# A change to a kernel

A Trainium2 kernel in Tile. Each change is traced through the code before it is run; then its result is given, and at the end why.

## The inputs

From the reference program:

~~~python
D_MODEL = 1024
BATCH = 1
SEQ = 256
DEPTH = 1
D_RNN = 1024
RNN_BLOCKS = 16
RNN_BW = D_RNN // RNN_BLOCKS
CONV_W = 4
LRU_C = 8.0
N_HEADS = 16
N_KV = 4
HEAD_DIM = 64
GROUP = N_HEADS // N_KV
WINDOW = 128
BLOCK_Q = 128
Q_DIM = N_HEADS * HEAD_DIM
KV_DIM = N_KV * HEAD_DIM
N_EXPERTS = 32
TOP_K = 4
D_FF = 1024
SWIGLU_LIMIT = 7.0
SWIGLU_ALPHA = 1.702
MOE_BLOCK = 128
EPS = 1e-6
SPLITS = (D_RNN, D_RNN, Q_DIM, KV_DIM, KV_DIM, D_MODEL, D_MODEL)
D_IN = sum(SPLITS)
DEPTH_2 = 2
GRID_W = 64
CTX_LEN = 256
CONV_CH = 512
CONV_WIDTH = 31
N_HEADS_2 = 8
V_DIM = 2 * HEAD_DIM
QK_W = N_HEADS_2 * 2 * HEAD_DIM
ATTN_W = N_HEADS_2 * V_DIM
Q_BLOCK = 128
ROPE_BASE = 10000.0
POOL_CH = 512
POOL_WINDOWS = (2, 4, 8, 16)
POOL_GROUP = POOL_CH // len(POOL_WINDOWS)
N_BRANCH = 3
D_FF_2 = -(-(8 * D_MODEL) // (3 * 256)) * 256
N_MOD = 6
COL_A = 0
COL_Q = COL_A + 2 * CONV_CH
COL_K = COL_Q + QK_W
COL_V = COL_K + QK_W
COL_P = COL_V + ATTN_W
COL_G = COL_P + POOL_CH
def setup_inputs(seed=0):
    out = dict(first_inputs(seed))
    for name, value in second_inputs(seed + 1).items():
        if name != "x":
            out[name + "_2"] = value
    return out
def setup_inputs(seed=0):
    import zlib
    import numpy as np
    out = dict(_drawn_inputs(seed))
    spreads = {}
    factors = {'norm_post_ffn': 3.899,
     'rg_b_a': 8.0,
     'rg_b_x': 8.0,
     'attn_sinks': 4.13,
     'router_b': 3.161,
     'moe_b1': 7.95,
     'moe_b2': 8.0,
     'g_pre_mix_2': 6.784,
     'g_post_mix_2': 7.201,
     'b_gate_2': 8.0,
     'conv_b_2': 8.0,
     'conv_ln_g_2': 8.0,
     'conv_ln_b_2': 8.0,
     'lam_q1_2': 8.0,
     'lam_k1_2': 8.0,
     'lam_q2_2': 4.056,
     'lam_k2_2': 4.667,
     'subln_g_2': 8.0,
     'g_pre_ffn_2': 5.383,
     'g_post_ffn_2': 7.511}
    for name, (base, spread) in spreads.items():
        noise = np.random.default_rng([zlib.crc32(name.encode()), seed]).standard_normal(out[name].shape)
        drawn = base * np.exp(spread * noise) if base else spread * noise
        out[name] = __import__('jax').numpy.asarray(drawn.astype(out[name].dtype))
    for name, factor in factors.items():
        out[name] = (out[name] * factor).astype(out[name].dtype)
    return out
~~~

## The kernel

This version passes the check below. Parts that the changes do not touch are left out, as marked.

~~~python
import math
from contextlib import ExitStack
import numpy as np
import concourse.bass as bass
import concourse.tile as tile
from concourse import mybir
F32 = mybir.dt.float32
F32R = mybir.dt.float32r
BF16 = mybir.dt.bfloat16
I32 = mybir.dt.int32
U32 = mybir.dt.uint32
AF = mybir.ActivationFunctionType
OP = mybir.AluOpType
AX = mybir.AxisListType
PSUM = bass.MemoryType.PSUM
EPS = 1e-6
NE = 32
BLK = 128
QUADS = [[(r + i, 32 * i, 32) for i in range(4)] for r in range(16, 28, 4)]
PAIRS = [[(r, 0, 64), (r + 1, 64, 64)] for r in list(range(2, 16, 2)) + [28]]
MIXED = [[(r, 0, 96), (31 - r, 96, 32)] for r in range(2)]
SETS = QUADS + PAIRS + MIXED
CAPS = [0] * NE
for _s in SETS:
    for _r, _o, _m in _s:
        CAPS[_r] = _m
CREDIT = {1: 0.0, 2: 0.5, 4: 0.4}
NEG = 1e30
HEADS = 16
CONVW = 31
WINS = (2, 4, 8, 16)
RAW = 7
RATIO_C = 0.36
START_B = 3
PRE_B = (2, 0, 9)
PRE_C = (8,)
HOLD = 4
RATIO_A = 1.15
CTX_STEPS = 78
REST = 4
def _fm(w):
    k, n = w.shape
    kt = k // 128
    c = 2048 // kt
    return w.reshape(kt, 128, n // c, c // 128, 128).transpose(2, 1, 3, 0, 4).reshape(n // c, 128, 2048)
def _tm(w):
    k, n = w.shape
    kt = k // 128
    return w.reshape(kt, 128, n // 256, 256).transpose(2, 1, 0, 3).reshape(n // 256, 128, kt * 256)
def _kt(h, l):
    return lambda k: (h[:, k, :], l[:, k, :])
def _consts():
# ... lines 53 to 73 left out
    for w in WINS:
        lo = np.clip(tok - w // 2, 0, 256)
        hi = np.clip(tok + w // 2, 0, 256)
        cinv.append(np.float32(1.0) / (hi - lo).astype(np.float32))
# ... lines 78 to 84 left out
    parts = dict(ident=ident, rank=rank, lower=lower, iota=iota, dist=dist, rot=rot,
                 cos=np.cos(ang), sin=np.sin(ang), cinv=cinv)
    off, o = {}, 0
    for k, v in parts.items():
        off[k] = (o, o + v.shape[1])
        o += v.shape[1]
    return np.ascontiguousarray(np.concatenate(list(parts.values()), axis=1).astype(np.float32)), off
_CST, _COFF = _consts()
def _layout(inputs):
# ... lines 94 to 96 left out
    def add(name, v):
        nonlocal n
        v = v.reshape(-1, 128).T
        cols[name] = (n, n + v.shape[1])
        n += v.shape[1]
        cw.append(v)
# ... lines 103 to 106 left out
    kd = lambda w: np.repeat(w.reshape(w.shape[:-1] + (4, 1, 64)), 2, axis=-2).reshape(w.shape[:-1] + (512,))
# ... lines 108 to 135 left out
    for name, v in (("b_v", b_in[3328:3584]), ("sink", f["attn_sinks"][0]), ("rb", f["router_b"][0]),
# ... lines 137 to 140 left out
        rw.append(v)
# ... lines 142 to 155 left out
    out["w_v1"] = _tm(w[:, 3328:3584])
# ... lines 157 to 183 left out
def drain(gen):
    for _ in gen:
        pass
class _Steps:
    def __init__(self, gen, limit):
        self.gen, self.limit, self.n = gen, limit, 0
# ... lines 190 to 193 left out
            raise StopIteration
        w = next(self.gen)
        self.n += w
        return w
def drive(main, side, ratio):
    acc = 0.0
    for w in main:
        acc += ratio * w
        while acc >= 1.0:
            acc -= 1.0
            if next(side, None) is None:
                acc = 0.0
                break
class _Path:
    def __init__(self, k, dense, score, side):
        self.k, self.dense, self.score, self.side = k, dense, score, side
        self.nd = self.ns = 0
        self.later, self.rate = [], 8
        self.ahead, self.cut, self.slots, self.wins = [], [], [], []
        self.holds, self.chain = [], False
    def psd(self):
        self.nd += 1
        return self.k.bank(self.dense[self.nd % len(self.dense)])
    def pss(self):
        self.ns += 1
        return self.k.bank(self.score[self.ns % len(self.score)])
    def put(self, i, f):
        while len(self.slots) <= i:
            self.slots.append([])
        self.slots[i].append(f)
    def tick(self, n=1):
        for _ in range(min(n, len(self.slots))):
            for f in self.slots.pop(0):
                f()
    def spread(self, n=None):
        for _ in range(len(self.later) if n is None else min(n, len(self.later))):
            self.later.pop(0)()
        for _ in range(min(2, len(self.wins))):
            self.wins.pop(0)()
    def spread_wins(self):
        while self.wins:
            self.wins.pop(0)()
    def pool(self, name, bufs=1):
        return self.k.tc.tile_pool(name=name, bufs=bufs, side=self.side, reuse_waits="tile")
class _Kernel:
    def __init__(self, tc, ctx, A, cols, rows, dbg=None):
        self.tc, self.nc, self.A = tc, tc.nc, A
        self.V, self.S, self.G, self.T = tc.nc.vector, tc.nc.scalar, tc.nc.gpsimd, tc.nc.tensor
        self.coff, self.roff = cols, rows
        self.dbg = dbg
        self.px = _Path(self, ["a"], ["b"], "left")
        self.pc = _Path(self, ["c"], ["c"], "right")
        self.cp = ctx.enter_context(self.px.pool("const"))
        self.rawp = ctx.enter_context(self.px.pool("raw", RAW))
        self.px.raws = self.pc.raws = self.rawp
        self.hlp = ctx.enter_context(self.px.pool("hl", 4))
        self.dp = ctx.enter_context(tc.tile_pool(name="dram", bufs=1, space=bass.MemoryType.DRAM))
        self.pp = ctx.enter_context(tc.tile_pool(name="ps", bufs=1, space=PSUM))
        nc = self.nc
        ncol = A["cols"].shape[1]
        self.cols = self.cp.tile([128, ncol], F32, name="cols")
        nc.sync.dma_start(self.cols, A["cols"])
        self.pw = self.cp.tile([128, 1], F32, name="pw")
        self.V.memset(self.pw, -0.5)
        self.eps = self.cp.tile([128, 1], F32, name="eps")
        self.V.memset(self.eps, EPS)
        self.ident = self.cst(self.cp, "ident")
        self.fill = None
        self.last = ()
        self.px.chain = True
# ... lines 264 to 268 left out
    def col(self, n, i=None):
        a, b = self.coff[n]
        return self.cols[:, a:b] if i is None else self.cols[:, a + i:a + i + 1]
    def row(self, pool, n):
        a, b = self.roff[n]
        t = pool.tile([128, b - a], F32, name="r_" + n)
        self.nc.sync.dma_start(t, self.A["rows"][:, a:b].to_broadcast([128, b - a]))
        return t
    def bank(self, tag):
        return self.pp.tile([128, 512], F32, name="ps_" + tag, tag=tag, bufs=2)
    def pst(self):
        return self.bank("t")
    def prefetch(self, p, srcs):
        p.ahead = [self.load(s) for s in srcs]
    def raw(self, p, src):
        return p.ahead.pop(0) if p.ahead else self.load(src, p.raws)
    def load(self, src, pool=None):
        t = (pool or self.rawp).tile([128, 2048], F32, name="raw", tag="raw")
        r, n = src.shape[-2:]
        self.nc.sync.dma_start(t[:r, :n], src)
        return t
    def split(self, p, src, n=1024):
        h = self.hlp.tile([128, 1024], F32R, name="wh", tag="wh")
        l = self.hlp.tile([128, 1024], F32R, name="wl", tag="wl")
        with ExitStack() as es:
            after = p.holds.pop(0) if p.holds else ()
            for i in after + (self.last if p.chain else ()):
                es.enter_context(self.tc.issue_after(i.ins))
            s = self.S.activation(h[:, :n], src, AF.Copy)
            self.V.tensor_sub(l[:, :n], src, h[:, :n].bitcast(F32))
        if p.chain:
            self.last = (s,)
        return h, l
    def fm(self, p, src, act, kt, use):
        raw = self.raw(p, src)
        nf = 8 // kt
        ps = None
        for half in range(2):
            wh, wl = p.cut.pop(0) if p.cut else self.split(p, raw[:, half * 1024:(half + 1) * 1024])
            for ft in range(nf):
                f = half * nf + ft
                if f % 2 == 0:
                    ps = p.psd().rearrange("p (f t) -> p f t", f=2)
                o = ps[:, f % 2]
                for k in range(kt):
                    w = slice((ft * kt + k) * 128, (ft * kt + k) * 128 + 128)
                    ah, al = act(k)
                    self.T.matmul(o, wh[:, w], ah, start=(k == 0), stop=False)
                    self.T.matmul(o, wh[:, w], al, start=False, stop=False)
                    self.T.matmul(o, wl[:, w], ah, start=False, stop=(k == kt - 1))
                if f % 2 == 1:
                    use(f - 1, ps)
                if kt == 8 or f % 2 == 1:
                    p.tick()
        p.spread(p.rate)
    def tm(self, p, src, act, kt, use):
        raw = self.raw(p, src)
        hv = []
        for k0 in range(0, kt, 4):
            n = min(4, kt - k0)
            hv.append(self.split(p, raw[:, k0 * 256:(k0 + n) * 256], n * 256))
        ps = p.psd().rearrange("p (a n) -> p a n", a=2)
        for t in range(2):
            for k in range(kt):
                wh, wl = hv[k // 4]
                w = slice((k % 4) * 256, (k % 4) * 256 + 256)
                ah, al = act(k)
                ah, al = ah[:, t * 128:(t + 1) * 128], al[:, t * 128:(t + 1) * 128]
                self.T.matmul(ps[:, t], ah, wh[:, w], start=(k == 0), stop=False)
                self.T.matmul(ps[:, t], al, wh[:, w], start=False, stop=False)
                self.T.matmul(ps[:, t], ah, wl[:, w], start=False, stop=(k == kt - 1))
            if t == 1:
                use(ps)
            p.tick()
        p.spread(p.rate)
    def tm2(self, p, srcs, act, kt, use):
        raws = [self.raw(p, src) for src in srcs]
        hv = []
        for raw in raws:
            for k0 in range(0, kt, 4):
                n = min(4, kt - k0)
                hv.append(self.split(p, raw[:, k0 * 256:(k0 + n) * 256], n * 256))
        nh = len(hv) // 2
        for t in range(2):
            ps = p.psd()
            for c in range(2):
                o = ps[:, c * 256:(c + 1) * 256]
                for k in range(kt):
                    wh, wl = hv[c * nh + k // 4]
                    w = slice((k % 4) * 256, (k % 4) * 256 + 256)
                    ah, al = act(k)
                    ah, al = ah[:, t * 128:(t + 1) * 128], al[:, t * 128:(t + 1) * 128]
                    self.T.matmul(o, ah, wh[:, w], start=(k == 0), stop=False)
                    self.T.matmul(o, al, wh[:, w], start=False, stop=False)
                    self.T.matmul(o, ah, wl[:, w], start=False, stop=(k == kt - 1))
# ... lines 364 to 372 left out
    def mod_group(self, st, wsrc, bsrc, post, g, gd, colT, parts, tag="c"):
        ps = self.bank(tag)
        for k in range(8):
            raw = self.load(wsrc[k * 128:(k + 1) * 128, g * 2048:(g + 1) * 2048])
            for j in range(4):
                self.T.matmul(ps[32 * j:32 * j + 32, :], st[:, k, :], raw[:, 512 * j:512 * (j + 1)],
# ... lines 379 to 384 left out
        if g:
            h = slice(64 * g - 64, 64 * g)
# ... lines 387 to 393 left out
        for ct, r in zip(colT, parts):
            self.V.tensor_copy(ct[:, g * 16:(g + 1) * 16].rearrange("p (j b) -> p b j", j=4), pt[:, :, :, r])
        yield 1
    def gain_row(self, pool, gd, j0, r, tag="grow"):
        g = pool.tile([128, 2048 if tag == "raw" else 1024], F32, name="grow", tag=tag, bufs=RAW if tag == "raw" else 1)[:, 0:1024]
        for jj in range(2):
            p = 32 * (j0 + jj) + r
            self.nc.sync.dma_start(g[:, jj * 512:(jj + 1) * 512], gd[p:p + 1, :].to_broadcast([128, 512]))
# ... lines 402 to 406 left out
    def rstd_to(self, r, ss, n, width):
        q = self.V.tensor_scalar(r, ss, 1.0 / width, EPS, op0=OP.mult, op1=OP.add)
        self.G.tensor_tensor(r, r, self.pw.to_broadcast([128, n]), op=OP.pow)
# ... lines 410 to 416 left out
    def transposed(self, pool, x, r, use, tiles=(0, 1)):
        for a in tiles:
# ... lines 419 to 425 left out
    def norm_fm(self, pool, x, r, Ac, Bc, hh, hl, turn=None, tag="nf"):
        fs = []
        def use(a, k, ps):
            f = pool.tile([128, 4, 128], F32, name="nf", tag=tag, bufs=2 if turn is None else 4)
            for kk in range(4):
                i = k + kk
                q = self.S.activation(f[:, kk], ps[:, kk], AF.Identity, bias=Bc[:, i:i + 1], scale=Ac[:, i:i + 1])
                if turn is not None:
                    self.pin(q)
            fs.append((a, k, f))
            if turn is None:
                split()
        def split():
            a, k, f = fs.pop(0)
            t = slice(a * 128, (a + 1) * 128)
            pin = self.pin if turn is not None else lambda i: i
            pin(self.V.tensor_copy(hh[:, k:k + 4, t], f))
            pin(self.V.tensor_sub(hl[:, k:k + 4, t], f, hh[:, k:k + 4, t].bitcast(F32)))
        if turn is None:
# ... lines 445 to 451 left out
    def res_part(self, pool, st, j, y, G, src, a, sl, x, acc=False):
# ... lines 453 to 455 left out
        both = a is None
        d = y[:, :, sl] if both else y[:, a, sl]
        g = G[:, None, sl].to_broadcast([128, 2, n]) if both else G[:, sl]
        if acc:
            self.V.tensor_add(src, d, src)
        tiles = [(0, src[:, 0]), (1, src[:, 1])] if both else [(a, src)]
        for i, s in tiles:
            self.S.activation(jk, s, AF.Square, accum_out=st[:, i, 0, j:j + 1])
        self.V.tensor_mul(d, src, g)
        if x is None:
            return
        for i, _ in tiles:
# ... lines 468 to 470 left out
    def res_end(self, pool, st, nj, y, x, a, ss, nr):
        V = self.V
        n = 3 if ss is not None else 1
# ... lines 474 to 477 left out
        if ss is not None:
# ... lines 479 to 482 left out
        for h in range(2):
            sl = slice(h * 512, (h + 1) * 512)
            self.pin(V.scalar_tensor_tensor(x[:, a, sl], y[:, a, sl], r, x[:, a, sl], op0=OP.mult, op1=OP.add))
    def dump(self, name, ap):
        if self.dbg is not None and name in self.dbg:
            self.nc.sync.dma_start(self.dbg[name], ap)
    def block1(self, x, xT, hook):
        nc, tc, A, V, S, G, T = self.nc, self.tc, self.A, self.V, self.S, self.G, self.T
        p = self.px
        modT = self.modT
        with ExitStack() as es:
            sp = es.enter_context(p.pool("b1"))
            Ac = sp.tile([128, 8], F32, name="Ac")
            V.scalar_tensor_tensor(Ac, modT[:, 8:16], 1.0, self.col("npm"), op0=OP.add, op1=OP.mult)
            esh = es.enter_context(ExitStack())
            hp = esh.enter_context(p.pool("b1h"))
            hh = hp.tile([128, 8, 256], F32R, name="hh")
            hl = hp.tile([128, 8, 256], F32R, name="hl")
            wi = A["w_in1"]
            self.prefetch(p, [wi[12]])
            p.cut = [self.split(p, p.ahead[0][:, i:i + 1024]) for i in (0, 1024)]
            with p.pool("b1n", 4) as np_:
                for k in range(8):
                    f = np_.tile([128, 256], F32, name="nf", tag="nf")
                    S.activation(hh[:, k, :], xT[:, k, :], AF.Identity, bias=modT[:, k:k + 1], scale=Ac[:, k:k + 1])
                    V.tensor_scalar(f, xT[:, k, :], Ac[:, k:k + 1], modT[:, k:k + 1], op0=OP.mult, op1=OP.add)
                    V.tensor_sub(hl[:, k, :], f, hh[:, k, :].bitcast(F32))
            act = _kt(hh, hl)
            lam = self.col("lam")
            e = sp.tile([128, 8], F32, name="spe")
            z = sp.tile([128, 8], F32, name="spz")
            z2 = sp.tile([128, 8], F32, name="spz2")
            q = sp.tile([128, 8], F32, name="spq")
            spl = sp.tile([128, 8], F32, name="spl")
            S.activation(e, lam, AF.Abs)
            S.activation(e, e, AF.Exp, scale=-1.0)
            G.tensor_scalar(z, e, 2.0, None, op0=OP.add)
            V.reciprocal(z, z)
            G.tensor_mul(z, z, e)
            G.tensor_mul(z2, z, z)
            G.memset(q, 1.0 / 19)
# ... lines 524 to 539 left out
            yrh = hp.tile([128, 8, 256], F32R, name="yrh")
            yrl = hp.tile([128, 8, 256], F32R, name="yrl")
            yah = hp.tile([128, 8, 256], F32R, name="yah")
            yal = hp.tile([128, 8, 256], F32R, name="yal")
            with ExitStack() as es1:
                rp = es1.enter_context(p.pool("b1r"))
                tp = es1.enter_context(p.pool("b1rt", 2))
# ... lines 547 to 554 left out
                def xr(ch):
                    def use(_, ps):
# ... lines 557 to 570 left out
                        al = tp.tile([128, 2, 256], F32, name="al", tag="al", bufs=1)
                        th = tp.tile([128, 2, 256], F32, name="th", tag="th", bufs=1)
                        def gates(f):
# ... lines 574 to 579 left out
                            S.activation(al[:, f], tr[:, f], AF.Exp, bias=n4[:, k:k + 1], scale=n4[:, k:k + 1])
                            S.activation(th[:, f], tr[:, f], AF.Tanh, bias=p4[:, k:k + 1], scale=p4[:, k:k + 1])
                        def scan():
# ... lines 583 to 589 left out
                            for f in range(2):
                                V.tensor_tensor_scan(hr[:, k0 + f, :], al[:, f], ti[:, f], 0.0, OP.mult, OP.add)
# ... lines 592 to 595 left out
                def gr(ch):
                    def use(_, ps):
# ... lines 598 to 605 left out
                        S.activation(u, u, AF.Tanh, scale=0.7978845608028654)
                        V.scalar_tensor_tensor(u, u, 1.0, z, op0=OP.add, op1=OP.mult)
                        V.scalar_tensor_tensor(u, u, 0.5, hr[:, k:k + 2, :], op0=OP.mult, op1=OP.mult)
                        S.activation(yrh[:, k:k + 2, :], u, AF.Copy)
                        V.tensor_sub(yrl[:, k:k + 2, :], u, yrh[:, k:k + 2, :].bitcast(F32))
                    self.fm(p, wi[4 + ch], act, 8, use)
                def kk(ch):
                    def use(_, ps):
                        for f in range(2):
                            kv = ch * 2 + f
                            S.activation(kz[:, kv, :], ps[:, f], AF.Identity, bias=self.col("b_k", kv))
                    self.fm(p, wi[12 + ch], act, 8, use)
                def vv():
                    self.tm(p, A["w_v1"][0], act, 8,
                            lambda ps: V.tensor_add(vt, ps, bv[:, None, :].to_broadcast([128, 2, 256])))
                def qq(ch):
                    def use(_, ps):
                        for f in range(2):
                            k = ch * 2 + f
                            qf = tp.tile([128, 256], F32, name="qf", tag="qf")
                            V.tensor_scalar(qf, ps[:, f], self.col("b_q", k), 0.125, op0=OP.add, op1=OP.mult)
                            for i, g in zip(((0, 2, 3), (1, 4, 5))[f], self.heads1(tp, k, qf, kz, vt, yah, yal)):
                                p.put(i, g)
                    self.fm(p, wi[8 + ch], act, 8, use)
                for f, a in ((kk, 0), (xr, 0), (kk, 1), (xr, 1), (vv, None), (xr, 2), (qq, 0), (xr, 3), (qq, 1),
                             (gr, 0), (qq, 2), (gr, 1), (qq, 3), (gr, 2), (gr, 3)):
                    f() if a is None else f(a)
# ... lines 633 to 635 left out
            tp = esh.enter_context(p.pool("b1mt", 2))
# ... lines 637 to 639 left out
            for ch in range(4):
# ... lines 641 to 643 left out
                def gate(b):
                    def use(_, ps):
# ... lines 646 to 648 left out
                        ta.append(t)
                    return use
                def first(_, ps):
                    V.scalar_tensor_tensor(m, ta[0], 1.0, ps, op0=OP.add, op1=OP.mult)
                def second(_, ps):
# ... lines 654 to 660 left out
                self.fm(p, wo[ch], _kt(yrh, yrl), 8, first)
# ... lines 662 to 664 left out
                self.fm(p, wo[4 + ch], _kt(yah, yal), 8, second)
                yield 1
            esh.close()
            mp = es.enter_context(p.pool("b1m"))
# ... lines 669 to 672 left out
            for ch in range(2):
                self.tm(p, A["w_out1"][ch], _kt(mh, ml), 8,
                        lambda ps, ch=ch: self.res_part(mp, st, ch, mix, g1, ps, None, slice(ch * 256, ch * 256 + 256), x))
                yield 1
            def last(a, ps):
                self.res_part(mp, st, 2, mix, g1, ps, a, slice(512, 1024), x)
                self.res_end(mp, st, 3, mix, x, a, self.ssx, self.nrx)
            self.tm2(p, [A["w_out1"][2], A["w_out1"][3]], _kt(mh, ml), 8, last)
            yield 2
        self.dump("x1", x)
    def heads1(self, at, f, qf, kz, vt, yah, yal):
        V, S, T, G = self.V, self.S, self.T, self.G
        kv = f // 2
        s = at.tile([128, 2, 384], F32, name="s1", tag="s1")
        sl = (slice(0, 256), slice(256, 384))
        d = at.tile([128, 2, 2], F32, name="d1", tag="d1")
        pTs = []
        def scores():
            ps2 = [self.px.pss() for _ in range(2)]
            for o, q, n in ((0, 128, 256), (256, 0, 128)):
                for hb, ps in enumerate(ps2):
                    r = slice(64 * hb, 64 * hb + 64)
                    T.matmul(ps[:, o:o + n], qf[r, q:q + 128], kz[r, kv, 0:n], start=True, stop=True, tile_position=(64 * hb, 0))
            for hb, ps in enumerate(ps2):
                h = 2 * f + hb
                V.scalar_tensor_tensor(s[:, hb], self.dist, -(2.0 ** (-8.0 * (h + 1) / HEADS)), ps[:, 0:384],
                                       op0=OP.mult, op1=OP.add)
            m = at.tile([128, 2, 2], F32, name="m1", tag="m1")
            V.reduce_max(m[:, 0], s[:, :, 0:256], axis=AX.X)
            V.reduce_max(m[:, 1], s[:, :, 256:384], axis=AX.X)
            sk = self.sink[:, None, 2 * f:2 * f + 2].to_broadcast([128, 2, 2])
            V.tensor_tensor(m, m, sk, op=OP.max)
            V.tensor_scalar(m, m, -1.0, None, op0=OP.mult)
            ek = at.tile([128, 2, 2], F32, name="ek1", tag="ek1")
            V.tensor_add(ek, m, sk)
            S.activation(ek, ek, AF.Exp)
            for b in range(2):
                for hb in range(2):
                    S.activation(s[:, hb, sl[b]], s[:, hb, sl[b]], AF.Exp, bias=m[:, b, hb:hb + 1],
                                 accum_out=d[:, b, hb:hb + 1])
            V.tensor_add(d, d, ek)
            V.reciprocal(d, d)
        def turned():
            for hb in range(2):
                pt = self.pst()
                for b in range(2):
                    V.tensor_scalar(s[:, hb, sl[b]], s[:, hb, sl[b]], d[:, b, hb:hb + 1], None, op0=OP.mult)
                for i in range(3):
                    T.transpose(pt[:, i * 128:(i + 1) * 128], s[:, hb, i * 128:(i + 1) * 128], self.ident)
                pT = at.tile([128, 384], F32, name="pT1", tag="pT1")
                S.activation(pT, pt[:, 0:384], AF.Copy)
                pTs.append(pT)
        def values():
            py = self.pst()
            for hb, pT in enumerate(pTs):
                o = py[hb * 64:(hb + 1) * 64]
                vs = slice(kv * 64, (kv + 1) * 64)
                T.matmul(o[:, 0:128], vt[:, 0, vs], pT[:, 256:384], start=True, stop=True, tile_position=(0, hb * 64))
                T.matmul(o[:, 128:256], vt[:, 0, vs], pT[:, 0:128], start=True, stop=False, tile_position=(0, hb * 64))
                T.matmul(o[:, 128:256], vt[:, 1, vs], pT[:, 128:256], start=False, stop=True, tile_position=(0, hb * 64))
# ... lines 733 to 735 left out
    def moe(self, x):
        nc, tc, A, V, S, G, T = self.nc, self.tc, self.A, self.V, self.S, self.G, self.T
        modT = self.modT
        p = self.px
        with ExitStack() as es:
            sp = es.enter_context(p.pool("moe"))
# ... lines 742 to 756 left out
            with p.pool("rt") as rp:
# ... lines 758 to 767 left out
                ones = one.to_broadcast([128, 128])
                ps = self.pst()
                for k in range(8):
                    T.matmul(ps[:, 0:NE], B2[:, k:k + 1].to_broadcast([128, 128]), rw[:, k, :], start=(k == 0), stop=(k == 7))
                V.tensor_add(rb, ps[:, 0:NE], rb)
                G.tensor_tensor(rw, rw, A2[:, :, None].to_broadcast([128, 8, NE]), op=OP.mult)
                xT = rp.tile([128, 8, 256], F32, name="xT")
                tops = []
                for a in range(2):
# ... lines 777 to 792 left out
                    V.tensor_tensor(oh, iota[:, None, 0:NE].to_broadcast([128, 4, NE]),
                                    f8[:, 0:4, None].to_broadcast([128, 4, NE]), op=OP.is_equal)
                    V.reduce_sum(mask[:, a], oh.rearrange("p j e -> p e j"), axis=AX.X)
                    tops.append((v8, oh))
                pc = self.pst().rearrange("p (a n) -> p a n", a=4)
                T.matmul(pc[:, 2, 0:NE], ones, mask[:, 0], start=True, stop=False)
                T.matmul(pc[:, 2, 0:NE], ones, mask[:, 1], start=False, stop=True)
                T.matmul(pc[:, 0, 0:NE], low, mask[:, 0], start=True, stop=True)
                T.matmul(pc[:, 1, 0:NE], low, mask[:, 1], start=True, stop=False)
                T.matmul(pc[:, 1, 0:NE], ones, mask[:, 0], start=False, stop=True)
                V.tensor_copy(cnt, pc[:, 2, 0:NE])
# ... lines 804 to 808 left out
                V.scalar_tensor_tensor(tmp, key, kcol[:, 0:1], one.to_broadcast([128, NE]), op0=OP.is_gt, op1=OP.mult,
# ... lines 810 to 813 left out
                V.scalar_tensor_tensor(posm, pc[:, 0:2, 0:NE], 1.0, mask, op0=OP.add, op1=OP.mult)
# ... lines 815 to 818 left out
                T.matmul(pr[:, 0, 0:NE], rk[:, 36:37].to_broadcast([128, 128]), S4, start=True, stop=True)
                T.matmul(pr[:, 1, 0:NE], kcol[:, 2:3].to_broadcast([128, 128]), S4, start=True, stop=True)
# ... lines 821 to 824 left out
                for a, (v8, oh) in enumerate(tops):
# ... lines 826 to 831 left out
                    V.tensor_tensor(oh, oh, v8[:, 0:4, None].to_broadcast([128, 4, NE]), op=OP.mult)
# ... lines 833 to 846 left out
            es2 = ExitStack()
            tp = es2.enter_context(p.pool("moet", 2))
# ... lines 849 to 855 left out
            def prep(rs):
# ... lines 857 to 859 left out
                for rr, o, m in rs:
# ... lines 861 to 864 left out
                    G.tensor_copy(sel[:, :, o:o + m], Sq[:, :, rr:rr + 1].to_broadcast([128, 4, m]))
                xg, ct = self.gather(tp, x, oh, og, A2, B2)
                return rs, xg, b1, sel, ct, acc
            def numbers(rs):
                return [nc.sync.value_load(ids[0:1, r:r + 1], min_val=0, max_val=NE - 1) for r, _, _ in rs]
            def ahead():
                if i == 0:
                    b2.append(self.load(A["b2"]))
                if i + 1 < len(SETS):
                    nxt.append(prep(SETS[i + 1]))
                    nums.append(numbers(SETS[i + 1]))
            nxt = [prep(SETS[0])]
            self.pc.chain = True
            for _ in range(START_B):
                yield 1
            self.prefetch(self.pc, [A["w_in2"][0][ch] for ch in PRE_B])
            self.pc.raws = es2.enter_context(p.pool("rawx"))
            nums = [numbers(SETS[0])]
            b2 = []
            for i in range(len(SETS)):
                yield from self.experts(tp, self.rawp, nums.pop(), *nxt.pop(), mid=ahead,
                                        first=None if i else (gT, b2))
            self.pc.raws = self.rawp
            es2.close()
            self.moe_ctx = es.pop_all()
            self.moe_state = (acc, posm, gate, cnt, iota, b1, A2, B2, nbi, idf, base)
    def moe_rest(self, x, g2):
        nc, tc, A, V, S, G, T = self.nc, self.tc, self.A, self.V, self.S, self.G, self.T
        acc, posm, gate, rem, iota, b1, A2, B2, nbi, idf, base = self.moe_state
        p = self.px
        with self.moe_ctx as es:
            tp = es.enter_context(p.pool("moeo"))
            self.last = ()
            n = nc.values_load(nbi[0:1, 0:1], min_val=0, max_val=2 * NE)
            with tc.For_i(0, n, 1):
# ... lines 900 to 910 left out
                for i, src in enumerate((posm[:, 0], posm[:, 1], base, gate[:, 0], gate[:, 1], idf)):
                    V.tensor_mul(tmp[:, i], one, src)
# ... lines 913 to 928 left out
                V.tensor_scalar(sel, rk[:, 32:36, None].to_broadcast([128, 4, 128]), S4, None, op0=OP.mult)
# ... lines 930 to 935 left out
            for a in range(2):
                for c in range(2):
                    sl = slice(c * 512, (c + 1) * 512)
# ... lines 939 to 941 left out
    def gather(self, tp, x, oh, og, A2, B2):
        V, S, T = self.V, self.S, self.T
        xg = tp.tile([128, 8, 128], F32, name="xg", tag="xg", bufs=1)
        for k in range(0, 8, 4):
            ps = self.pst().rearrange("p (k n) -> p k n", k=4)
            for kk in range(4):
                d = slice((k + kk) * 128, (k + kk + 1) * 128)
# ... lines 949 to 959 left out
    def weights(self, pool, src, es, i):
        nc = self.nc
        def at(e):
            return src[bass.ds(e, 1)].rearrange("a p n -> p (a n)")
        if pool is not self.rawp:
            for j in range(2):
                t = pool.tile([128, 1024], F32, name="raw", tag="raw")
                nc.sync.dma_start(t, at(es[0] * (src.shape[0] // NE) + i)[:, j * 1024:(j + 1) * 1024])
                yield [t]
        elif len(es) < 4:
            ts = []
            for e in es:
                t = pool.tile([128, 2048], F32, name="raw", tag="raw")
                nc.sync.dma_start(t, at(e * (src.shape[0] // NE) + i))
                ts.append(t)
            for j in range(2):
                yield [t[:, j * 1024:(j + 1) * 1024] for t in ts]
        else:
            for j in range(2):
                ts = []
                for k, e in enumerate(es):
                    if k % 2 == 0:
                        t = pool.tile([128, 2048], F32, name="raw", tag="raw")
                    h = t[:, (k % 2) * 1024:(k % 2) * 1024 + 1024]
                    nc.sync.dma_start(h, at(e * (src.shape[0] // NE) + i)[:, j * 1024:(j + 1) * 1024])
                    ts.append(h)
                yield ts
    def experts(self, tp, rawp, es, rs, xg, b1, sel, ct, acc, mid=None, first=None):
        V, S, T, A = self.V, self.S, self.T, self.A
        n = len(es)
        parts = []
        for i, (_, o, m) in enumerate(rs):
            if m == 96:
                parts += [(slice(o, o + 64), i), (slice(o + 64, o + 96), i)]
            else:
                parts.append((slice(o, o + m), i))
        credit = CREDIT[n] if n == 4 else CREDIT[n] / 2
        aT = tp.tile([128, 8, 128], F32, name="aT", tag="aT", bufs=1)
        for hf in range(2):
            pg = self.bank("a")
            pl = self.bank("a")
            for j, ps in enumerate((pg, pl)):
                T.matmul(ps, sel[:, 2 * hf + j], b1, start=True, stop=False)
            k = 0
            for kc in range(4):
                for ws in self.weights(rawp, A["w1"], es, hf * 4 + kc):
                    for ps, o in ((pg, 0), (pl, 512)):
                        for c, i in parts:
                            T.matmul(ps[c], xg[:, k, c], ws[i][:, o:o + 512],
                                     start=False, stop=(k == 7), tile_position=(0, c.start))
                    k += 1
                    if k < 8:
                        yield credit
# ... lines 1013 to 1023 left out
            yield credit
        if mid is not None:
            mid()
        py = [self.bank("b") for _ in range(2)]
        f = 0
        for fc in range(4):
            for ws in self.weights(rawp, A["w2"], es, fc):
                for h in range(2):
                    for c, i in parts:
# ... lines 1033 to 1035 left out
                if f < 8:
                    yield credit
# ... lines 1038 to 1040 left out
        for a in range(2):
            for h in range(2):
                ps = self.pst()
                hs = slice(h * 512, (h + 1) * 512)
                if first is not None:
# ... lines 1046 to 1049 left out
                    continue
                T.matmul(ps, ct[:, a, :], y[:, hs], start=True, stop=True)
                V.tensor_add(acc[:, a, hs], acc[:, a, hs], ps)
        yield credit
    def layer(self, p, l, x, mod, own, end=None):
        nc, tc, A, V, S, G, T = self.nc, self.tc, self.A, self.V, self.S, self.G, self.T
# ... lines 1056 to 1059 left out
        with ExitStack() as es:
            sp = es.enter_context(p.pool(nm))
# ... lines 1062 to 1087 left out
            with ExitStack() as es2:
                hp = es2.enter_context(p.pool(nm + "h"))
                hh = hp.tile([128, 8, 256], F32R, name="hh2")
                hl = hp.tile([128, 8, 256], F32R, name="hl2")
                with p.pool(nm + "n") as np_:
# ... lines 1093 to 1098 left out
                    self.norm_fm(np_, xs, nr, Ax[:, 0], mT[:, 0:8], hh, hl)
# ... lines 1100 to 1105 left out
                y, xs = yield from self.mixer(c, _kt(hh, hl), sp, mod["g"], r, st, x, end1)
            tp = es.enter_context(p.pool(nm + "t"))
# ... lines 1108 to 1114 left out
            elif self.fill is not None:
# ... lines 1116 to 1118 left out
            with p.pool(nm + "f") as fp, ExitStack() as es2:
                hp = es2.enter_context(p.pool(nm + "g"))
                hh = hp.tile([128, 8, 256], F32R, name="hh3")
                hl = hp.tile([128, 8, 256], F32R, name="hl3")
                if own:
                    self.norm_fm(fp, xs, nr, Ax[:, 1], mT[:, 24:32], hh, hl, tag="fs")
                else:
                    with p.pool(nm + "m") as np_:
                        self.norm_fm(np_, xs, nr, Ax[:, 1], mT[:, 24:32], hh, hl,
# ... lines 1128 to 1133 left out
                def end2(a):
                    self.res_end(sp, st, 3, y, xs, a, None if xr is None else ss, nr)
                    if end is not None:
                        for h in range(2):
                            sl = slice(h * 512, (h + 1) * 512)
                            (nc.gpsimd if own else nc.sync).dma_start(end[:, a, sl], xs[:, a, sl])
                yield from self.ffn(c, fp, _kt(hh, hl), es2.close, y, g, st, xr, end2)
        if not own:
            self.dump(f"xl{l}", x)
    def ctx_kv(self, p, l, x, mod):
        A, V, S = self.A, self.V, self.S
        wi = A["w_in2"][l]
        mT = mod["T"][1]
        with p.pool(f"kv{l}") as hp:
            Ax = hp.tile([128, 8], F32, name="Akv")
            V.scalar_tensor_tensor(Ax, mT[:, 8:16], 1.0, self.col(f"gpm{l}"), op0=OP.add, op1=OP.mult)
            hh = hp.tile([128, 8, 256], F32R, name="hh4")
            hl = hp.tile([128, 8, 256], F32R, name="hl4")
            with p.pool(f"kvn{l}") as np_:
# ... lines 1153 to 1157 left out
                self.norm_fm(np_, xs, ss, Ax, mT[:, 0:8], hh, hl)
            yield 1
            act = _kt(hh, hl)
            with p.pool(f"kvs{l}") as kp:
                for ch in range(4):
                    kc = kp.tile([128, 2, 256], F32, name="kc", tag="kc")
                    vc = kp.tile([128, 2, 256], F32, name="vc", tag="vc")
                    self.fm(p, wi[8 + ch], act, 8, lambda _, ps: S.activation(kc, ps, AF.Copy))
                    yield 1
                    self.tm(p, wi[12 + ch], act, 8, lambda ps: S.activation(vc, ps, AF.Copy))
# ... lines 1168 to 1172 left out
    def ffn(self, c, hp, act, done, y, g, st, xr, end):
        A, V, S, T = self.A, self.V, self.S, self.T
        l, p = c["l"], c["p"]
        w1 = A["w_f1"][l]
        for kg, (f0, f1) in enumerate(((0, 8), (8, 16), (16, 22))):
            av = []
            for ch in range(f0 // 2, f1 // 2):
                ah = hp.tile([128, 2, 256], F32R, name="ah", tag="ah", bufs=5)
                al = hp.tile([128, 2, 256], F32R, name="al", tag="al", bufs=5)
                s = hp.tile([128, 2, 256], F32, name="fs", tag="fs", bufs=2)
                def use1(_, ps):
                    S.activation(s, ps, AF.Tanh, scale=0.5)
                    V.scalar_tensor_tensor(s, s, 1.0, ps, op0=OP.add, op1=OP.mult)
                def use2(_, ps):
                    V.tensor_mul(s, s, ps)
                    S.activation(ah, s, AF.Copy, scale=0.5)
                    V.scalar_tensor_tensor(al, s, 0.5, ah.bitcast(F32), op0=OP.mult, op1=OP.subtract)
# ... lines 1190 to 1195 left out
                av.append((ah, al))
# ... lines 1197 to 1199 left out
            for ci in range(4 if kg < 2 else 2):
                def use(ps):
# ... lines 1202 to 1206 left out
                    else:
                        self.res_part(hp, st, ci, y, g, ps, None, slice(ci * 256, ci * 256 + 256), xr, True)
                self.tm(p, wf[ci], act2, f1 - f0, use)
                yield 1
        def last(a, ps):
            self.res_part(hp, st, 2, y, g, ps, a, slice(512, 1024), xr, True)
# ... lines 1213 to 1220 left out
        V, T, G = self.V, self.T, self.G
        ps = self.pst()[:, 0:256]
        T.matmul(ps, self.rot, z, start=True, stop=True)
# ... lines 1224 to 1227 left out
    def mixer(self, c, act, sp, modg, r, st, x, end):
        nc, tc, A, V, S, G, T = self.nc, self.tc, self.A, self.V, self.S, self.G, self.T
# ... lines 1230 to 1234 left out
        with ExitStack() as es:
            cp = es.enter_context(p.pool(nm + "c"))
            es4 = es.enter_context(ExitStack())
            vp = es4.enter_context(p.pool(nm + "v"))
            pp = None if own else es4.enter_context(p.pool(nm + "p"))
            es3 = es.enter_context(ExitStack())
            op = es3.enter_context(p.pool(nm + "o"))
# ... lines 1242 to 1244 left out
            def gate(tp, j, ch, bufs=3):
                def use(_, ps):
# ... lines 1247 to 1252 left out
            with ExitStack() as es2:
                ap = es2.enter_context(p.pool(nm + "a"))
                tp = es2.enter_context(p.pool(nm + "at", 2))
# ... lines 1256 to 1265 left out
                for ch in range(4):
# ... lines 1267 to 1269 left out
                    def usek(_, ps):
# ... lines 1271 to 1279 left out
                    def useq(_, ps):
                        rp = []
                        for f in range(2):
                            q = qz[f]
                            if own:
                                for i in range(2):
                                    rr = slice(64 * i, 64 * i + 64)
                                    S.activation(q[rr, i, :], ps[rr, f], AF.Copy, scale=0.125)
                            else:
                                z = tp.tile([128, 256], F32, name="rz", tag="rz")
                                S.activation(z, ps[:, f], AF.Copy, scale=0.125)
                                rp.append(lambda z=z, q=q: self.rope(tp, z, q))
                        bl, ends = [], []
                        for f in range(2):
                            o.append(op.tile([128, 256], F32, name="o", tag="o", bufs=9))
                            b, e = self.head2(c, tp, f, qz[f], kT[:, f, :], v, nk, o[-1])
                            bl += b
                            ends.append(e)
# ... lines 1298 to 1310 left out
                    self.tm(p, wi[12 + ch], act, 8, usev)
# ... lines 1312 to 1320 left out
                if not own:
                    for ch in range(4):
                        gate(op, 1, ch, 4)
                        if ch == 0:
                            p.spread_wins()
                            for f, _ in mix:
                                f()
                        elif ch == 1:
                            for _, f in mix:
# ... lines 1330 to 1335 left out
            def merge(ch, ps, first=False):
                t = ta.pop(ch)
# ... lines 1338 to 1343 left out
            tp = es3.enter_context(p.pool(nm + "ot"))
            oh = tp.tile([128, 8, 256], F32R, name="oh")
            ol = []
            for k in range(8):
                S.activation(oh[:, k, :], o[k], AF.Copy)
                ol.append(op.tile([128, 256], F32R, name="ol", tag="o", bufs=9))
                V.tensor_sub(ol[k], o[k], oh[:, k, :].bitcast(F32))
            for ch in range(4):
# ... lines 1352 to 1354 left out
                self.fm(p, wy[ch], lambda k: (oh[:, k, :], ol[k]), 8, lambda _, ps, ch=ch: merge(ch, ps, True))
                yield 1
            es3.close()
            with ExitStack() as es2:
                pp = es2.enter_context(p.pool(nm + "q"))
# ... lines 1360 to 1363 left out
                for j, y0, aa in ((2, 6, _kt(ph, pl)), (0, 4, lambda k: (ch_[:, k, :], cl_[k]))):
# ... lines 1365 to 1379 left out
            with p.pool(nm + "mm") as mp:
# ... lines 1381 to 1390 left out
                for ci in range(2):
                    self.tm(p, wo[ci], _kt(mh, ml), 8,
                            lambda ps, ci=ci: self.res_part(mp, st, ci, y, g, ps, None, slice(ci * 256, ci * 256 + 256), xr))
                    yield 1
                def last(a, ps):
                    self.res_part(mp, st, 2, y, g, ps, a, slice(512, 1024), xr)
                    end(a, y)
                self.tm2(p, [wo[2], wo[3]], _kt(mh, ml), 8, last)
                yield 2
        return y, x
    def head2(self, c, tp, f, q, kT, v, nk, of):
        V, S, T = self.V, self.S, self.T
# ... lines 1403 to 1408 left out
        def scores(b):
# ... lines 1410 to 1415 left out
            if nk == 256:
# ... lines 1417 to 1420 left out
                src = [ps[:, 0], ps[:, 1]]
            else:
                src = []
                for i in range(2):
                    src.append(p.pss())
                    h = slice(64 * i, 64 * i + 64)
                    T.matmul(src[i], q[h, b * 128:(b + 1) * 128], kT[h], start=True, stop=True, tile_position=(64 * i, 0))
                for i in range(2):
                    V.tensor_reduce(m[:, i:i + 1], src[i], axis=AX.X, op=OP.max, negate=True)
            for i in range(2):
                S.activation(e[i], src[i], AF.Exp, bias=m[:, i:i + 1], accum_out=d[:, i:i + 1])
# ... lines 1432 to 1466 left out
    def conv2(self, c, i, act, w, cp, tp, gp=None):
        A, V, S, G = self.A, self.V, self.S, self.G
        l, p, cw = c["l"], c["p"], c["cw"]
        wi = A["w_in2"][l]
        ts = (tp if gp is None else gp).tile([128, 2, 256], F32, name="cg", tag="tg", bufs=1 if gp is None else 4)
        def use1(_, ps):
            S.activation(ts, ps, AF.Tanh, scale=0.5)
        def use2(_, ps):
# ... lines 1475 to 1478 left out
            for f in range(2):
                k = i * 2 + f
                wk = cp.tile([128, 256], F32, name="wv", tag="wv", bufs=5)
                w.append(wk)
                S.activation(wk, u[:, f, 0:256], AF.Identity, scale=cw[:, k:k + 1], bias=self.col(f"cb2{l}", k))
                for j in range(1, CONVW):
# ... lines 1485 to 1487 left out
                    p.later.append(tap)
# ... lines 1489 to 1492 left out
    def norm2(self, c, w, wh, cp, pp):
        V, S, T = self.V, self.S, self.T
        l, p, hln = c["l"], c["p"], c["hln"]
        p.spread()
        one = pp.tile([128, 1], F32, name="ones2")
        V.memset(one, 1.0 / 512)
        ones = one.to_broadcast([128, 128])
# ... lines 1500 to 1512 left out
        wl = []
        for k in range(4):
# ... lines 1515 to 1519 left out
            S.activation(wh[:, k, :], t, AF.Copy, scale=0.5)
            wl.append(cp.tile([128, 256], F32R, name="wvl", tag="wv", bufs=5))
            V.scalar_tensor_tensor(wl[k], t, 0.5, wh[:, k, :].bitcast(F32), op0=OP.mult, op1=OP.subtract)
        return wl
    def pool2(self, c, act, cp, tp=None):
        nc, A, V, S, G, T = self.nc, self.A, self.V, self.S, self.G, self.T
# ... lines 1526 to 1530 left out
        wc = self.rawp.tile([128, 2048], F32, name="raw", tag="raw")
# ... lines 1532 to 1536 left out
        for i in range(2):
            def use(_, ps, i=i):
# ... lines 1539 to 1542 left out
                for f in range(2):
# ... lines 1544 to 1546 left out
                    ds.append(d)
# ... lines 1548 to 1558 left out
                    while s < w:
                        p.wins.append(add)
                        s *= 2
                    p.wins.append(mean)
# ... lines 1563 to 1571 left out
    def mods(self, st, l, w, gd, T, parts, gs=(0, 1, 2)):
        for g in gs:
            yield from self.mod_group(st, w, self.A["bmod"][l], self.A["post"][l], g, gd, T, parts)
    def run(self, out):
        nc, A, V = self.nc, self.A, self.V
# ... lines 1577 to 1585 left out
        V.tensor_copy(st1, s1[:, :, None].to_broadcast([128, 8, 32]))
        st2 = cp.tile([128, 8, 32], F32, name="st2")
        s2 = self.silu_cols(cp, self.col("c2"), 8, "s2")
        V.tensor_copy(st2[:, :, 0:16], s2[:, :, None].to_broadcast([128, 8, 16]))
        s3 = self.silu_cols(cp, self.col("cc2"), 8, "s3")
        V.tensor_copy(st2[:, :, 16:32], s3[:, :, None].to_broadcast([128, 8, 16]))
        mods = []
        for l in range(2):
            mods.append(dict(g=dp.tile([128, 512], F32, name=f"mg{l}"),
# ... lines 1595 to 1599 left out
        xT = self.rawp.tile([128, 2048], F32, name="raw", tag="raw").rearrange("p (k t) -> p k t", k=8)
# ... lines 1601 to 1605 left out
        with self.px.pool("modp", 1) as self.modp:
# ... lines 1607 to 1612 left out
            cside = _Steps(self.layer(self.pc, 0, ctx, mods[0], True, end=xcd), CTX_STEPS - REST)
# ... lines 1614 to 1619 left out
        g2 = self.gain_row(self.rawp, self.modg, 2, 0, "raw")
        cside.limit = CTX_STEPS
        self.prefetch(self.pc, [A["w_f2b"][0][i] for i in range(4 - REST, 4)])
# ... lines 1623 to 1625 left out
        def side_c():
            yield from mod_steps(1)
            yield from self.ctx_kv(self.pc, 1, xcd, mods[1])
# ... lines 1629 to 1638 left out
def kernel(**inputs):
# ... lines 1640 to 1643 left out
    A, feed = {}, {}
    for name, a in arrays.items():
        A[name] = nc.dram_tensor(f"in_{name}_dram", a.shape, mybir.dt.from_np(a.dtype), kind="ExternalInput").ap()
# ... lines 1647 to 1652 left out
~~~

## The check

Each version is built for the chip and then run in the instruction-level simulator with its race detector on. The run must end, and the outputs must be finite and agree with the reference within bounds. A version can fail by a data race, a semaphore race, a deadlock, NaN or inf, wrong values, a read of memory that it has not written, or a refusal by the build. The simulator fills memory that was never written with NaN and refuses most reads of bytes that still belong to an earlier tile. Tile gives a tile its slot at its first write; tiles of one tag take their slots in the order in which the code first writes them, while other ready work may be reordered; a deadlock over slots is found when the kernel is built. The race detector takes semaphore waits and drains, with what follows from them, as order. Queue order serves between TensorE's matmuls and transposes, except in the row-tile case below; on another engine it does not order a compute instruction's write after an earlier compute instruction's read, whatever the distance. It also counts as data races, when nothing orders them, two engines on one PSUM bank and 32-partition quadrant, reads included; two matmuls from different row tiles of one tiling mode into one bank and quadrant; and two Pool instructions in which different Q7 cores both read or both write the same 16 partitions, the cores being counted from each operand's start partition. A wait on an engine's compute instruction covers its earlier compute instructions. Most reads of SBUF or PSUM bytes last written under another tensor's name are refused, padding included.

## Change 1, to the kernel above

~~~diff
--- before.py
+++ after.py
@@ -313,6 +313,10 @@
                 for k in range(kt):
                     w = slice((ft * kt + k) * 128, (ft * kt + k) * 128 + 128)
                     ah, al = act(k)
+                    if al is None:
+                        self.T.matmul(o, wl[:, w], ah[:, 0], start=(k == 0), stop=False)
+                        self.T.matmul(o[:, None, :].to_broadcast([128, 2, 256]), wh[:, w], ah, start=False, stop=(k == kt - 1))
+                        continue
                     self.T.matmul(o, wh[:, w], ah, start=(k == 0), stop=False)
                     self.T.matmul(o, wh[:, w], al, start=False, stop=False)
                     self.T.matmul(o, wl[:, w], ah, start=False, stop=(k == kt - 1))
@@ -496,8 +500,8 @@
             V.scalar_tensor_tensor(Ac, modT[:, 8:16], 1.0, self.col("npm"), op0=OP.add, op1=OP.mult)
             esh = es.enter_context(ExitStack())
             hp = esh.enter_context(p.pool("b1h"))
-            hh = hp.tile([128, 8, 256], F32R, name="hh")
-            hl = hp.tile([128, 8, 256], F32R, name="hl")
+            hb = hp.tile([128, 2, 8, 256], F32R, name="hb")
+            hh, hl = hb[:, 0], hb[:, 1]
             wi = A["w_in1"]
             self.prefetch(p, [wi[12]])
             p.cut = [self.split(p, p.ahead[0][:, i:i + 1024]) for i in (0, 1024)]
@@ -507,7 +511,8 @@
                     S.activation(hh[:, k, :], xT[:, k, :], AF.Identity, bias=modT[:, k:k + 1], scale=Ac[:, k:k + 1])
                     V.tensor_scalar(f, xT[:, k, :], Ac[:, k:k + 1], modT[:, k:k + 1], op0=OP.mult, op1=OP.add)
                     V.tensor_sub(hl[:, k, :], f, hh[:, k, :].bitcast(F32))
-            act = _kt(hh, hl)
+            act = lambda k: (hb[:, :, k, :], None)
+            actt = _kt(hh, hl)
             lam = self.col("lam")
             e = sp.tile([128, 8], F32, name="spe")
             z = sp.tile([128, 8], F32, name="spz")
@@ -616,7 +621,7 @@
                             S.activation(kz[:, kv, :], ps[:, f], AF.Identity, bias=self.col("b_k", kv))
                     self.fm(p, wi[12 + ch], act, 8, use)
                 def vv():
-                    self.tm(p, A["w_v1"][0], act, 8,
+                    self.tm(p, A["w_v1"][0], actt, 8,
                             lambda ps: V.tensor_add(vt, ps, bv[:, None, :].to_broadcast([128, 2, 256])))
                 def qq(ch):
                     def use(_, ps):
~~~

### Trace

1. The hunks in order.
 - `fm`: a new branch for `al is None`. It issues two matmuls instead of three, the second with output `o[:, None, :].to_broadcast([128, 2, 256])`. It touches the PSUM bank behind `p.psd()`, plus `wh` and `wl`.
 - `block1`, tiles: `hh` and `hl` become halves of one tile `hb`, shape [128, 2, 8, 256] F32R, in pool `b1h`.
 - `block1`, act: `act` now returns `(hb[:, :, k, :], None)`, and `actt` is the old pair form.
 - `vv`: `tm` receives `actt`.
 - No semaphore, PSUM tag or pool setting is touched.

2. Space and shape of `hb`. Per partition it is 2 × 8 × 256 × 4 = 16384 bytes. The two old tiles were 8192 bytes each, so the total is equal. `hb[:, 0]` is [128, 8, 256], the shape `hh` had, so `hh[:, k, :]` is still [128, 256] and `hl[:, k, :]` starts 2048 elements later in the row. Growth is zero.

3. Who writes `hb` before the first read? The loop over k = 0..7 writes `hh[:, k, :]` by `S.activation(hh[:, k, :], xT[:, k, :], AF.Identity, ...)` and `hl[:, k, :]` by `V.tensor_sub(hl[:, k, :], f, hh[:, k, :].bitcast(F32))`. At k=0 these are elements 0..255 and 2048..2303; at k=4, 1024..1279 and 3072..3327; at k=7, 1792..2047 and 3840..4095. The union is all 4096 elements of the row, all under the name `hb`. The first TensorE reader, `self.fm(p, wi[12 + ch], act, 8, use)`, is traced after the loop, so Tile records a dependency on both writers. The subtraction reads one half and writes the other, with no overlap. Never-written bytes are ruled out by the full coverage.

4. Who consumes the new pair form? The printed users of `act` in `block1` are `kk`, `gr` and `qq`, all through `fm`. The `xr` call and the gate calls in the second half of `block1` lie in left-out lines. `tm` slices both members of the pair and cannot take this form, but the only printed `tm` call with these activations is `vv`, and the diff gives it `actt`. The later `tm` and `tm2` calls use `_kt(mh, ml)`. In `layer`, `ctx_kv` and `mixer` the activations come from `_kt` or a pair such as `(oh[:, k, :], ol[k])`, whose second member is a real operand, so these take the old branch.

5. Operand shapes in the new branch, kt=8, nf=1. For half 0, f=0: `ps = p.psd().rearrange("p (f t) -> p f t", f=2)` gives [128, 2, 256], and `o` is columns 0..255. At k=0, `w` is 0..127. The first matmul has stationary `wl[:, 0:128]`, moving `ah[:, 0]` = [128, 256], output `o` [128, 256]. The second has stationary `wh[:, 0:128]`, moving `ah` = [128, 2, 256] with steps 2048 and 1, which is 512 columns, and an output that names 512 positions with steps 0 and 1. The Trainium skill's TensorE page sets the moving limit at 128×512, so 512 is exactly allowed. The output addresses remain inside 1024 bytes of a single 2 KiB bank. All operands are F32R from SBUF and the result is fp32 in PSUM. Partitions are dim 0 in every operand, and the step 2048 stays within the 4096-element row. For half 1, f=1: `o` is columns 256..511 of the same bank, with the same bounds.

6. Arithmetic. The old triple was wh·hi + wh·lo + wl·hi. The new first matmul gives wl·hi. The second streams 256 columns of hi and then 256 columns of lo through `wh`, giving wh·hi and wh·lo. If both passes land as additions, the same three products are summed, in another order; the F32 rounding difference is tiny.

7. Written bits, by hand. At k=0 the first matmul has `start=True`: the bits of the bank are cleared, columns 0..255 are overwritten with wl·hi, and their bits are set. The second has `start=False`, so position j in 0..255 finds its bit set and adds wh·hi; position 256+j addresses column j again, finds the bit set and adds wh·lo. At k=4 both matmuls have start False, and all three terms add. At k=7 the second carries `stop=True`. Had the doubled matmul been first with start, its second pass would be in doubt; the order chosen means no bit changes state during the doubled pass.

8. Does the second naming of a column lose the first one's addition? The warning about a destination that names an element more than once concerns DMAs. The PSUM page describes a matmul without `first_mm` as adding where the bit is set, element by element, and the TensorE page streams one moving column per cycle. The second visit to column j is 256 columns after the first, not adjacent. The Trainium skill does not say outright what a step of 0 in a matmul output does, so the per-element rule carries this step. An evaluation that read all 512 old values first and then stored would keep only wh·lo on top and drop the main product. No printed line shows that behaviour, so this remains the open risk.

9. Zero region between f=0 and f=1. At f=1, k=0 the start clears bits over the whole bank, including columns 0..255. The f=0 group has already issued its stop at k=7 and receives no more matmuls, and only bits are cleared, not data. `use(f - 1, ps)` reads both halves afterwards. The sum of f=0 is intact.

10. Races and slots. All writers of `o` are full-array TensorE instructions in queue order, with no `tile_position`, so no second row tile meets the bank. The reader in `use` follows the last matmul through Tile's dependency. `hlp` and `raw` allocations and the `chain` and `holds` logic in `split` are unchanged, and the matmuls still read each `wh` and `wl` before their release. No new wait cycle appears.

11. Weighing. Space, initialisation, consumers, bits and ordering hold from printed lines. The riskiest access is the output `o[:, None, :].to_broadcast([128, 2, 256])`. It closes on element-by-element accumulation, with every bit already set by `self.T.matmul(o, wl[:, w], ah[:, 0], start=(k == 0), stop=False)`. If it fails, lost additions giving finite wrong values are the likeliest form, with a refused overlapping output behind that. The forecast is a pass, with real doubt on that one operand.

Verdict before the run: it passes the check (chance of passing: 59 in 100).

### Result

The version was refused by the build.

~~~text
AssertionError: Matmult output 0 (ps_a_338): the access pattern [[512, 128], [0, 2], [1, 256]] ([step, count] pairs, steps in elements) names some elements more than once. No semaphore wait can go between two writes of one instruction, and bass does not define which of them stays (an accumulating DMA loses additions). Name each element once, or split the instruction into several, each waiting for the one before to complete.
  line 200, in drive: for w in main:
  line 637, in block1: f() if a is None else f(a)
  line 622, in kk: self.fm(p, wi[12 + ch], act, 8, use)
  line 318, in fm: self.T.matmul(o[:, None, :].to_broadcast([128, 2, 256]), wh[:, w], ah, start=False, stop=(k == kt - 1))
~~~

## Why change 1 failed

Another version passed the same check. Against the failing version (the hunks that bear on the fault; 5 others are left out):

~~~diff
--- before.py
+++ after.py
@@ -313,10 +331,6 @@
                 for k in range(kt):
                     w = slice((ft * kt + k) * 128, (ft * kt + k) * 128 + 128)
                     ah, al = act(k)
-                    if al is None:
-                        self.T.matmul(o, wl[:, w], ah[:, 0], start=(k == 0), stop=False)
-                        self.T.matmul(o[:, None, :].to_broadcast([128, 2, 256]), wh[:, w], ah, start=False, stop=(k == kt - 1))
-                        continue
                     self.T.matmul(o, wh[:, w], ah, start=(k == 0), stop=False)
                     self.T.matmul(o, wh[:, w], al, start=False, stop=False)
                     self.T.matmul(o, wl[:, w], ah, start=False, stop=(k == kt - 1))
@@ -500,8 +514,8 @@
             V.scalar_tensor_tensor(Ac, modT[:, 8:16], 1.0, self.col("npm"), op0=OP.add, op1=OP.mult)
             esh = es.enter_context(ExitStack())
             hp = esh.enter_context(p.pool("b1h"))
-            hb = hp.tile([128, 2, 8, 256], F32R, name="hb")
-            hh, hl = hb[:, 0], hb[:, 1]
+            hh = hp.tile([128, 8, 256], F32R, name="hh")
+            hl = hp.tile([128, 8, 256], F32R, name="hl")
             wi = A["w_in1"]
             self.prefetch(p, [wi[12]])
             p.cut = [self.split(p, p.ahead[0][:, i:i + 1024]) for i in (0, 1024)]
@@ -511,8 +525,7 @@
                     S.activation(hh[:, k, :], xT[:, k, :], AF.Identity, bias=modT[:, k:k + 1], scale=Ac[:, k:k + 1])
                     V.tensor_scalar(f, xT[:, k, :], Ac[:, k:k + 1], modT[:, k:k + 1], op0=OP.mult, op1=OP.add)
                     V.tensor_sub(hl[:, k, :], f, hh[:, k, :].bitcast(F32))
-            act = lambda k: (hb[:, :, k, :], None)
-            actt = _kt(hh, hl)
+            act = _kt(hh, hl)
             lam = self.col("lam")
             e = sp.tile([128, 8], F32, name="spe")
             z = sp.tile([128, 8], F32, name="spz")
@@ -621,7 +634,7 @@
                             S.activation(kz[:, kv, :], ps[:, f], AF.Identity, bias=self.col("b_k", kv))
                     self.fm(p, wi[12 + ch], act, 8, use)
                 def vv():
-                    self.tm(p, A["w_v1"][0], actt, 8,
+                    self.tm(p, A["w_v1"][0], act, 8,
                             lambda ps: V.tensor_add(vt, ps, bv[:, None, :].to_broadcast([128, 2, 256])))
                 def qq(ch):
                     def use(_, ps):
~~~

The refused line is `self.T.matmul(o[:, None, :].to_broadcast([128, 2, 256]), wh[:, w], ah, start=False, stop=(k == kt - 1))`. Its output pattern is printed in the message as `[[512, 128], [0, 2], [1, 256]]`: 128 partitions, then a dim of step 0 and count 2, then 256 columns. It names 2 × 256 = 512 positions per partition but only 256 distinct elements, so each column of `o` is named twice. The builder asserts that a matmul output names each element once. The rule comes from the message; its stated reason is that no semaphore wait can go between two writes of one instruction and that it does not define which write stays.

The stack shows `kk` calling `self.fm(p, wi[12 + ch], act, 8, use)`. `kk` is the first entry of the call list, `(kk, 0)`, so the first doubled matmul traced ends the build, on every schedule.

The repair deletes the `al is None` branch and restores `hh`, `hl` and `act = _kt(hh, hl)`. Each of the three products is then its own matmul with output `o` of [128, 256], step 1. That cures the fault: no output names an element twice.

On a chip. The build refuses this version, so no program exists and nothing reaches a chip.

The trace in hindsight. Step 8 went wrong. It asked whether the second naming of a column loses the first addition, and set the warning aside because it "concerns DMAs". It then let "the per-element rule" carry the case. A statement about accumulation into set bits was taken as leave for an output that revisits an element inside one instruction. Step 7 had already assumed the same, when it had position 256+j add wh·lo to the column that position j had written, and step 11 counted the bits as settled.

Step 5 wrote down the deciding fact, an output that "names 512 positions with steps 0 and 1", and tested column limit, bank, dtypes, partitions and row, but not whether an element repeats. `to_broadcast` on an output against 256 distinct columns showed the repeat before any run. The Trainium skill's DMA page gives the same reason for its rule, that no semaphore wait can go between two writes of one DMA, which should have raised the question of a build check.

Step 11 ranked lost additions ahead of the refusal of the overlapping output. The refusal is what came.

To carry over. When a change puts `to_broadcast`, or any step of 0 with a count above 1, on the output of a matmul, count the distinct elements that the pattern names: the builder refuses an output that names one twice, even where accumulation is intended.
